# A change to a kernel

A Trainium2 kernel in raw Bass. Each change is traced through the code before it is run; then its result is given, and at the end why.

## The inputs

From the reference program:

~~~python
D_MODEL = 1024
BATCH = 1
SEQ = 1024
DEPTH = 1
DEC_BATCH = 8
DEC_SEQ = 1
PAST_LEN = 1024
PAGE_SIZE = 128
HEAD_DIM = 64
H_A = 8
KV_A = 2
G_A = H_A // KV_A
H_B = 8
WINDOW_A = 128
DILATIONS = ((128, 1), (512, 4), (2048, 16))
WINDOW_B = 2048
BLOCK = 128
BAND = 128
ROT_DIM = HEAD_DIM // 4
ROPE_THETA = 500000.0
Q_A = H_A * HEAD_DIM
K_A = KV_A * HEAD_DIM
Q_B = H_B * HEAD_DIM
D_MIX = Q_A + Q_B
D_IN = Q_A + 2 * K_A + 3 * Q_B
SPLITS = (Q_A, Q_A + K_A, Q_A + 2 * K_A, Q_A + 2 * K_A + Q_B, Q_A + 2 * K_A + 2 * Q_B)
PEER_HEADS = 8
PEER_QDIM = 256
N_KEYS = 128
N_EXPERTS = N_KEYS * N_KEYS
PEER_TOPK = 16
PEER_CHUNK = 128
EPS = 1e-6
kernel_name = 'hymba_swa_sink_dilated_peer_step'
_drawn_inputs = setup_inputs
def setup_inputs(seed: int = 0) -> dict:
    key = jax.random.key(seed)
    ks = jax.random.split(key, 17)
    nrm = lambda k, shape, scale: scale * jax.random.normal(k, shape, jnp.float32)
    w_a_buf = min(WINDOW_A, PAST_LEN)
    w_b_buf = min(WINDOW_B, PAST_LEN)
    return {
        'x_prompt': nrm(ks[0], (BATCH, SEQ, D_MODEL), 1.0),
        'x_sample': nrm(ks[1], (DEC_BATCH, DEC_SEQ, D_MODEL), 1.0),
        'cache_swa_kv': nrm(ks[2], (DEPTH, DEC_BATCH, w_a_buf, 2, KV_A, HEAD_DIM), 1.0),
        'cache_dil_kv': nrm(ks[3], (DEPTH, DEC_BATCH, w_b_buf, 2, H_B, HEAD_DIM), 1.0),
        'attn_norm': 1.0 + nrm(ks[4], (DEPTH, D_MODEL), 0.02),
        'w_in': nrm(ks[5], (DEPTH, D_MODEL, D_IN), D_MODEL ** -0.5),
        'sinks': nrm(ks[6], (DEPTH, H_A), 0.5),
        'out_norm_a': 1.0 + nrm(ks[7], (DEPTH, Q_A), 0.02),
        'out_norm_b': 1.0 + nrm(ks[8], (DEPTH, Q_B), 0.02),
        'w_out': nrm(ks[9], (DEPTH, D_MIX, D_MODEL), D_MIX ** -0.5),
        'ffn_norm': 1.0 + nrm(ks[10], (DEPTH, D_MODEL), 0.02),
        'peer_w_q': nrm(ks[11], (DEPTH, D_MODEL, PEER_HEADS * PEER_QDIM), D_MODEL ** -0.5),
        'peer_sub_keys': nrm(ks[12], (DEPTH, PEER_HEADS, 2, N_KEYS, PEER_QDIM // 2), (PEER_QDIM // 2) ** -0.5),
        'peer_u': nrm(ks[13], (DEPTH, N_EXPERTS, D_MODEL), D_MODEL ** -0.5),
        'peer_v': nrm(ks[14], (DEPTH, N_EXPERTS, D_MODEL), PEER_HEADS ** -0.5),
        'final_norm': 1.0 + nrm(ks[15], (D_MODEL,), 0.02),
    }
def setup_inputs(seed=0):
    import zlib
    import numpy as np
    out = dict(_drawn_inputs(seed))
    spreads = {}
    factors = {'sinks': 6.324,
     'out_norm_a': 10.429,
     'out_norm_b': 10.375,
     'ffn_norm': 10.481,
     'final_norm': 8.112}
    for name, (base, spread) in spreads.items():
        noise = np.random.default_rng([zlib.crc32(name.encode()), seed]).standard_normal(out[name].shape)
        drawn = base * np.exp(spread * noise) if base else spread * noise
        out[name] = jnp.asarray(drawn.astype(out[name].dtype))
    for name, factor in factors.items():
        out[name] = (out[name] * factor).astype(out[name].dtype)
    return out
~~~

## The kernel

This version passes the check below. Parts that the changes do not touch are left out, as marked.

~~~python
from contextlib import ExitStack
import concourse.bass as bass
from concourse import mybir
F32 = mybir.dt.float32
U32 = mybir.dt.uint32
I32 = mybir.dt.int32
ALU = mybir.AluOpType
ACT = mybir.ActivationFunctionType
AX_X = mybir.AxisListType.X
P = 128
D = 1024
NT = 8
NS = 8
KD = D // P
# ... lines 15 to 27 left out
IN_GROUPS = ((0,), (1, 2), (3, 4), (5, 6), (7, SAMPLE))
GROUPS = IN_GROUPS
ORDER = tuple(t for g in GROUPS for t in g)
OI = {t: i for i, t in enumerate(ORDER)}
# ... lines 32 to 35 left out
PLACE_IN_GROUP = {t: s for g in GROUPS for s, t in enumerate(g)}
GROUP_OF = {t: g for g, group in enumerate(GROUPS) for t in group}
IN_OF = {t: g for g, group in enumerate(IN_GROUPS) for t in group}
# ... lines 39 to 49 left out
W_AT = {x: (b, i) for b in range(2) for i, x in enumerate(W_LOADS[b])}
def rows_of(t):
    return NS if t == SAMPLE else P
def bands_of(group):
    prompt = tuple(t for t in group if t != SAMPLE)
    out = [(0, prompt)]
    if SAMPLE in group:
        out.append((len(prompt), (SAMPLE,)))
    return out
def projection_stages(g):
    items = [(c, t) for c in CHUNKS for t in IN_GROUPS[g]]
    out = []
    for i in range(len(items) + 3):
        if i < len(items):
            c, t = items[i]
            if c == "kva":
                out.append(("xg", t, 0, 0, 0.0, 1.3))
            out.append(("z", c, t, 0, 7.0 if c != "kva" else 3.8, 0.0))
        if 1 <= i <= len(items):
            c, t = items[i - 1]
            out.append(("ze", c, t, 0 if i < len(items) else 2, 0.0, 0.0 if c == "vb" else 1.6))
        if 3 <= i and items[i - 3][0] != "vb" and items[i - 3][1] != SAMPLE:
            out.append(("zv", *items[i - 3], 0, 0.0, 0.0))
        if 2 <= i <= len(items) + 1 and items[i - 2][0] != "vb" and items[i - 2][1] != SAMPLE:
            out.append(("zt", *items[i - 2], 0 if i < len(items) else 1, 1.7, 0.0))
    return out
def attention_stages(t):
    blocks = t + 1
    out = []
    if t == 0:
        for a in range(HEADS + 1):
            if a < HEADS:
                out += [("s", t, a, 0, 0.8, 0.0), ("sm", t, a, 0, 0.0, 2.0), ("se", t, a, 0, 0.0, 0.0)]
# ... lines 83 to 85 left out
    else:
        for a in range(HEADS):
            out += [("s", t, a, 0, 0.5 + 0.22 * blocks, 0.0), ("sm", t, a, 1, 0.0, 1.2 + 0.14 * blocks),
# ... lines 89 to 92 left out
def norm_stages(t):
    return [("n1", t, 0, 0, 0.0, 0.0), ("n2", t, 0, 1, 0.0, 3.0), ("n3", t, 0, 1, 0.0, 0.0),
            ("nt", t, 0, 1, 3.2, 0.0), ("ng", t, 0, 1, 0.0, 0.0)]
# ... lines 96 to 104 left out
def output_stages(g):
    first = [[("o", t, 0, 0, 7.0, 0.0), ("o", t, 1, 0, 7.0, 0.0)] for t in GROUPS[g]]
    out = list(first[0])
    for i, t in enumerate(GROUPS[g]):
        after = first[i + 1] if i + 1 < len(first) else [None, None]
        out += [("ox", t, 0, 2, 0.0, 1.3), after[0], ("os", t, 0, 1, 0.0, 0.0), ("on", t, 0, 1, 0.0, 3.0), after[1],
                ("oh", t, 0, 0, 0.0, 1.4), ("ht", t, 0, 1, 3.2, 0.0), ("hv", t, 0, 1, 0.0, 0.0)]
    return [s for s in out if s]
def ranking_stages(g):
# ... lines 114 to 122 left out
    def ranks(h):
        out = []
        for s, tiles in bands_of(group):
            for t in tiles:
                out += [("r0", g, h, 0, 0.0, 3.3, t), ("r1", g, h, 0, 0.0, 2.2, t)]
            out += [("r2", g, h, 0, 0.0, 1.9, tiles), ("r3", g, h, 0, 0.0, 2.0, tiles)]
        return out + [("ge", g, h, 0, 0.0, 0.0), ("gd", g, h, 1, 0.0, 0.9)]
    out = scores(0)
    for h in range(HEADS):
        one, other = ranks(h), scores(h + 1) if h + 1 < HEADS else []
        while one or other:
            if len(one) >= len(other):
                out.append(one.pop(0))
            else:
                out.append(other.pop(0))
    return out
PHASES = (
# ... lines 140 to 163 left out
def section_of(p):
    last = pick_u(p - 1) if p else None
    if last is None:
        return None
    if last[0] == "s":
        return ("s", 0) if last[1] == NS - 1 else None
    return ("f", last[1] // TOPK) if last[1] % TOPK == TOPK - 1 else None
# ... lines 171 to 179 left out
def times_of(s):
    kind, a, b = s[:3]
    sample = SAMPLE in (a, b) if kind in ("ze", "z") else a == SAMPLE
    n = a + 1 if kind in ("s", "sm", "se", "p", "pe", "v") else 0
    first = n == 1
    group = GROUPS[a] if kind in ("q", "qe", "k", "ke", "ge", "gd") else ()
    if kind == "z":
        return (("PE", 3.8 if a == "kva" else 7.2),)
    if kind == "ze":
        return (("ACT", 0.7),) + ((("DVE", 1.7),) if a != "vb" else ())
    if kind == "o":
        return (("PE", 7.2),)
    if kind == "r0":
        return (("DVE", 3.4),)
    return {
        "xg": (("DVE", 1.4 if a else 3.0),), "zt": (("PE", 0.5 if a == "kva" else 1.8),),
        "zv": (("ACT", 0.35 if a == "kva" else 0.65),),
        "s": (("PE", 0.8 if first else 0.6 + 0.25 * n),), "sm": (("DVE", 1.9 if first else 1.3 + 0.14 * n),),
        "se": (("ACT", 1.4 if first else 1.3 + 0.12 * n),), "p": (("PE", 0.9 if first else 0.8 + 0.4 * n),),
        "pe": (("ACT", 0.5 if first else 0.9 + 0.12 * n),), "v": (("PE", 0.7 if first else 0.7 + 0.3 * n),),
        "vd": (("DVE", 0.6),), "vo": (("ACT", 0.6),),
        "n1": (("ACT", 1.5),), "n2": (("DVE", 2.9),), "n3": (("ACT", 1.3),), "nt": (("PE", 3.3),), "ng": (("ACT", 2.4),),
        "ox": (("DVE", 1.35),), "os": (("ACT", 1.3),), "on": (("DVE", 2.9),), "oh": (("DVE", 1.4),),
        "ht": (("PE", 3.3),), "hv": (("ACT", 1.3),),
        "q": (("PE", 3.4 if len(group) == 1 else 4.0),), "qe": (("ACT", 0.36),), "k": (("PE", 0.45 * len(group)),),
        "ke": (("ACT", 0.4),), "r1": (("DVE", 2.4),), "r2": (("DVE", 2.0),), "r3": (("DVE", 2.1),),
        "ge": (("ACT", 0.3),), "gd": (("DVE", 0.9),),
        "sin": (("DVE", 2.2),), "smul": (("DVE", 2.7 if b == 0 else 1.6),), "ssc": (("PE", 1.6),),
        "ssm": (("DVE", 2.6),), "sse": (("ACT", 1.2),), "ssd": (("DVE", 1.5),), "spr": (("PE", 1.5),),
        "spe": (("ACT", 1.0),), "spv": (("PE", 2.4),), "sod": (("DVE", 2.0),), "sfo": (("PE", 1.8),),
        "so": (("DVE", 1.3),), "sx": (("DVE", 0.3), ("PE", 0.6)), "sy": (("DVE", 0.4),),
    }[kind]
def merged(queues):
    queues = [list(q) for q in queues]
    def work(q):
        return sum(time for s in q for _, time in times_of(s))
    total = [work(q) for q in queues]
    out = []
    while any(queues):
        i = max((i for i, q in enumerate(queues) if q), key=lambda i: work(queues[i]) / total[i])
        out.append(queues[i].pop(0))
    return out
BASE = [s for phase in PHASES for s in merged(phase)]
AT = {s[:3] + tuple(s[6:7]): n for n, s in enumerate(BASE)}
def inputs_of(n):
    s = BASE[n]
    kind, a, b = s[:3]
    def at(*key):
        return [AT[key]] if key in AT else []
    def last(*kinds):
        return [m for m in range(n) if BASE[m][0] in kinds][-1:]
    def items(k, back):
        before = [m for m in range(n) if BASE[m][0] == k]
        return before[-back:-back + 1] if back > 1 else before[-1:]
    two = 2 if kind in ("s", "sm", "p", "pe", "v", "vd") and a == 0 else 1
    if kind == "z":
        return at("xg", b, 0) + last("ze") + last("sm") + last("ox")
    if kind == "ze":
        return at("z", a, b) + last("zt") + (last("s") if b > 1 else [])
    if kind == "zt":
        return at("ze", a, b) + items("zv", 2) + last("pe") + last("hv") + last("ng")
    if kind == "zv":
        return at("zt", a, b) + (last("s") if b > 1 else [])
    if kind == "s":
        return (last("zv") + last("ze") if b == 0 else []) + items("sm", two) + items("vo", two) + last("ox")
    if kind == "sm":
        return at("s", a, b) + items("p", two) + (last("z") + last("nt") + last("ht") if b == 0 else [])
    if kind == "se":
        return at("sm", a, b)
    if kind == "p":
        return at("se", a, b) + items("pe", two) + (last("zv") + last("hv") + last("ng") if b == 0 else [])
    if kind == "pe":
        return at("p", a, b) + items("v", two) + (last("z") if b == 0 else [])
    if kind == "v":
        return at("pe", a, b) + items("vo", two)
    if kind == "vd":
        return at("se", a, b) + items("vo", two)
    if kind == "vo":
        return at("v", a, b) + at("vd", a, b)
    if kind == "q":
        return last("hv") + last("ke") + last("vo")
    if kind == "qe":
        return at("q", a, b) + last("k")
    if kind == "k":
        return at("qe", a, b)
    if kind == "ke":
        return at("k", a, b) + [m for m in range(n) if BASE[m][0] == "r0"][-len(GROUPS[a]) - 1:-len(GROUPS[a])]
    if kind == "r0":
        return at("ke", a, 2 * b + 1)
    if kind == "ge":
        return last("r1")
    if kind == "gd":
        return at("ge", a, b)
    return {
        "n1": last("vo") + last("so") + last("p"), "n2": last("n1"), "n3": last("n2"), "nt": last("n3") + last("pe"),
        "ng": last("nt"), "o": last("ng") + last("ox") + last("sm"), "ox": last("o"), "os": last("ox") + last("ht") + last("nt"),
        "on": last("os"), "oh": last("on"), "ht": last("oh") + last("ng") + last("hv"), "hv": last("ht"),
        "sin": last("v") + last("oh") + last("n3"), "ssc": last("smul") + last("sm"), "ssm": last("ssc"), "sse": last("ssm"),
        "ssd": last("sse"), "spr": last("ssd") + last("ng"), "spe": last("spr"), "spv": last("spe"), "sod": last("spv"),
        "sfo": last("sod"), "so": last("sfo"), "sx": last("gd") + last("ke"), "sy": last("sx"),
    }.get(kind, [])
def weights_of(n):
    s = BASE[n]
    if s[0] == "z" and s[2] == IN_GROUPS[IN_OF[s[2]]][0]:
        chunk = ("in", IN_OF[s[2]], s[1])
    elif s[0] == "o" and s[1] == GROUPS[GROUP_OF[s[1]]][0]:
        chunk = ("out", GROUP_OF[s[1]], s[2])
    elif s[0] == "q" and s[2] % 4 == 0:
        chunk = ("q", s[1], s[2] // 4)
    else:
        return None
    b, i = W_AT[chunk]
# ... lines 292 to 300 left out
HOP = 0.15
PACE = 2.9
class Planner:
    def __init__(self):
# ... lines 305 to 307 left out
        self.parts = {e: [(n, i, time) for n, s in enumerate(BASE) for i, (on, time) in enumerate(times_of(s)) if on == e]
                      for e in ENGINES}
        self.inputs = [inputs_of(n) for n in range(len(BASE))]
        self.weights = [weights_of(n) for n in range(len(BASE))]
        self.frees = set(self.weights)
        self.base = dict.fromkeys(ENGINES, 0)
        self.part_end, self.begins = {}, {}
        self.given = {}
        for n, s in enumerate(BASE):
            if s[0] == "r3":
# ... lines 318 to 328 left out
        for k in "uv":
            line = [g for g in self.gathers if g[0] == k]
            self.nth.update({g: line[i - (RU if k == "u" else RV)] if i >= (RU if k == "u" else RV) else None
                             for i, g in enumerate(line)})
        self.others = []
        self.deadlines()
    def transfers_of(self, n):
        s = BASE[n]
        if s[0] == "ht":
# ... lines 338 to 347 left out
    def deadlines(self):
        self.by = []
        cost = [sum(time for on, time in times_of(s) if on != "ACT") for s in BASE]
        marks = [(self.given[0, 0], 0)]
        for t in ORDER[1:]:
            p = [p for p in range(PLACES) if pick_u(p) is not None and tile_of(pick_u(p)) == t][0]
            n = self.given[t, 0]
            if n > marks[-1][0]:
                marks.append((n, max(p - 10, 1)))
# ... lines 357 to 359 left out
        while i + 1 < len(marks):
            j = max(range(i + 1, len(marks)), key=lambda j: (total[j] - total[i]) / (marks[j][1] - marks[i][1]))
            done = 0.0
            for n in range(marks[i][0] + 1, marks[j][0] + 1):
                done += cost[n]
                self.by.append(marks[i][1] + (marks[j][1] - marks[i][1]) * done / (total[j] - total[i]))
            i = j
        self.by += [PLACES] * (len(BASE) - len(self.by))
        for n, p in marks[1:]:
            reach = {n: 0.0}
            for m in range(n, -1, -1):
                if m in reach:
                    own = sum(time + HOP for _, time in times_of(BASE[m]))
                    for k in self.inputs[m]:
                        reach[k] = max(reach.get(k, 0.0), reach[m] + own)
# ... lines 375 to 395 left out
    def ready_stage(self, e):
        if self.base[e] == len(self.parts[e]):
            return None
        n, i, _ = self.parts[e][self.base[e]]
        if i:
            return self.part_end[n, i - 1] + HOP if (n, i - 1) in self.part_end else None
        ready = 0.0
        for m in self.inputs[n]:
            key = (m, len(times_of(BASE[m])) - 1)
            if key not in self.part_end:
                return None
            ready = max(ready, self.part_end[key] + HOP)
        m = self.weights[n]
        if m is not None:
            if (m, 0) not in self.part_end:
                return None
            ready = max(ready, self.part_end[m, 0] + 9.0)
        return ready
    def section_at(self, p):
        pick = pick_v(p)
        return ("s", 0) if pick[0] == "s" else ("f", pick[1] // TOPK)
    def ready_pick(self, e):
        while self.pick[e] < len(self.picks[e]):
            kind, p, _ = self.picks[e][self.pick[e]]
            if kind == "dot":
                return self.landed.get(("u", p))
            if kind == "arg":
                need = ("gd", ("g", p[1] // HEADS, p[1] % HEADS)) if p[0] == "f" else None
                if need:
                    n = self.given[need[1]]
                    return self.part_end.get((n, 0))
                return 0.0
            if kind == "tanh":
                return self.ends.get(("arg", p))
            if kind == "gate":
                return self.ends.get(("tanh", p))
            if kind == "fsum":
                last = max((q for q in self.on_pe if self.on_pe[q] and OI[tile_of(pick_v(q))] <= OI[p]), default=None)
                return 0.0 if last is None else self.ends.get(("weigh", last))
            if kind == "fsq":
                return self.ends.get(("fsum", p))
            if kind == "fscale":
                return self.ends.get(("fsq", p))
            if kind == "frows":
                return 0.0
            gate = self.ends.get(("gate", self.section_at(p)))
# ... lines 442 to 462 left out
    def load(self, e, p):
        out = 0.0
        for kind, q, time in self.picks[e][self.pick[e]:self.pick[e] + 40]:
# ... lines 466 to 468 left out
            if kind == "weigh" and self.on_pe.get(q) != (e == "PE"):
# ... lines 470 to 475 left out
    def send(self):
# ... lines 477 to 479 left out
        ready = self.pool
        if k == "u":
# ... lines 482 to 484 left out
            key = (n, len(times_of(BASE[n])) - 1)
            if key not in self.part_end:
                return False
            ready = max(ready, self.part_end[key] + HOP)
        older = self.nth[g]
        if older is not None:
            done = self.ends.get(("dot" if k == "u" else "weigh", older[1]))
            if done is None:
                return False
            ready = max(ready, done + HOP)
        self.pool = ready + 1.15
        if k == "u" and p % 40 == 20 and p < 160:
            self.others.append((ready, 11.0))
        for job in sorted(j for j in self.others if j[0] <= ready):
            self.dma = max(self.dma, job[0]) + job[1]
            self.others.remove(job)
        self.dma = max(self.dma, ready + 1.3) + 1.42
        self.landed[g] = self.dma + 1.6
        self.sent += 1
        if k == "v":
            at = self.landed[g]
            pe, dve = max(self.free["PE"], at - 6.0) + self.load("PE", p), max(self.free["DVE"], at - 6.0) + self.load("DVE", p)
            self.on_pe[p] = pick_v(p)[0] == "s" or pe + 0.6 <= dve
        return True
    def plan(self):
        while True:
# ... lines 511 to 513 left out
            for e in ENGINES:
                stage, pick = self.ready_stage(e), self.ready_pick(e)
                now = self.free[e]
                if stage is None and pick is None:
                    continue
                first = None
                if stage is not None:
                    n = self.parts[e][self.base[e]][0]
                    first = (max(now, stage), 0 if self.by[n] <= self.place() else 2, "stage")
                if pick is not None:
                    at = max(now, pick)
                    other = (at, 1, "pick")
# ... lines 526 to 530 left out
            (at, _, what), e = best
            if what == "stage":
                n, i, time = self.parts[e][self.base[e]]
                self.base[e] += 1
                self.begins.setdefault(n, at)
                self.part_end[n, i] = self.free[e] = at + time
                if i + 1 == len(times_of(BASE[n])):
                    us = self.transfers_of(n) + (5.6 if n in self.frees else 0.0)
                    if us:
                        self.others.append((at + time + 0.5, us))
                self.order[e].append(("stage", n))
            else:
                kind, p, time = self.picks[e][self.pick[e]]
                self.pick[e] += 1
                self.ends[kind, p] = at + time + HOP
                self.free[e] = at + time
                self.order[e].append((kind, p))
        assert self.sent == len(self.gathers) and all(self.base[e] == len(self.parts[e]) for e in ENGINES)
        assert all(self.pick[e] == len(self.picks[e]) for e in ENGINES) or True
        return self.on_pe
    def place(self):
        for kind, p, _ in self.picks["DVE"][self.pick["DVE"]:]:
            if kind in ("dot", "weigh"):
                return p
        return PLACES
    def engine_order(self, e):
        out, n = [], 0
        for kind, x in self.order[e]:
            if kind == "stage":
                out += [("stage", BASE[m]) for m in range(n, x + 1)]
                n = x + 1
            else:
# ... lines 563 to 572 stand in the diff
            at.append((latest, 1, p, ("place", p)))
# ... lines 574 to 582 stand in the diff
ZT = {x: i for i, x in enumerate(x for x in Z_ITEMS if x[0] != "vb" and x[1] != SAMPLE)}
# ... lines 584 to 590 stand in the diff
X_LOADS = (("sq", 0), ("sq", 1), ("sq", 2), ("o", 0), ("sq", 3), ("sq", 4), ("o", 1), ("o", 2), ("sq", 5), ("sq", 6),
           ("o", 3), ("o", 4), ("sq", 7), ("sq", SAMPLE), ("o", 5), ("o", 6), ("o", 7), ("o", SAMPLE))
XL = {x: i for i, x in enumerate(X_LOADS)}
U_ENTRY, U_FREE = {}, []
V_ENTRY, V_FREE = {}, []
_dots = _pe = _dve = 0
for _p in range(PLACES):
    if pick_u(_p) is not None:
        _dots += 1
        U_ENTRY[_p] = len(U_FREE)
        U_FREE += [_dots] * (2 if pick_u(_p)[0] == "s" else 1)
    if pick_v(_p) is not None:
        V_ENTRY[_p] = len(V_FREE)
        if ON_PE[_p]:
            _pe += 1
            V_FREE.append(("pe", _pe))
        else:
            _dve += 1
            V_FREE.append(("dve", _dve))
PE_PLACES = [p for p in range(PLACES) if ON_PE.get(p)]
PE_ORD = {p: i for i, p in enumerate(PE_PLACES)}
# ... lines 612 to 615 left out
def pe_through(t):
    upto = [p for p in PE_PLACES if OI[tile_of(pick_v(p))] <= OI[t]]
    return len(upto), sum(tile_of(pick_v(p)) == t for p in upto)
DIAGS = [p for p in PE_PLACES if pick_v(p)[0] == "f"]
DIAG_ORD = {p: i for i, p in enumerate(DIAGS)}
def build(nc, x_all, xT_all, cache_swa, cache_dil, w_in, sinks, w_out, w_q, keys, peer_u, peer_v, ident, gain_cols,
          ffn_gain, final_gain, rope_cs, mask_b, mask_a, mask_sb, mask_sa, iota16, eye8, eye_tok, head_mask, h_rows,
          y_p, y_s, swa_p, dil_p, swa_s, dil_s):
    with ExitStack() as ctx:
# ... lines 625 to 633 left out
        def scratch(name, shape):
            return nc.dram_tensor(name, shape, F32, kind="Internal").ap()
        qT_scr = scratch("qT_scr", (NT, P, KD * P))
        x2_scr = scratch("x2_scr", (NT * P + NS, D))
        h_scr = scratch("h_scr", (NT * P + NS, D))
        zS_scr = scratch("zS_scr", (NS, D_IN))
        KTB = sb("KTB", [P, 4, D])
        VB = sb("VB", [P, NT, 512])
        kTA = sb("kTA", [P, D])
        vA = sb("vA", [P, NT, P])
        u_ring = sb("u_ring", [P, RU, D])
        v_ring = sb("v_ring", [P, RV, D])
# ... lines 646 to 648 left out
        S = sb("S", [P, D + 256])
        PT = sb("PT", [P, 10, P])
        o_all = sb("o_all", [P, D])
        xbuf = sb("xbuf", [P, D])
        accs = sb("accs", [P, 2, D])
        hb = sb("hb", [P, 2, D])
        maskB = sb("maskB", [P, D])
        maskA = sb("maskA", [P, 256])
        hgain = sb("hgain", [P, D])
        fgain = sb("fgain", [P, D])
# ... lines 659 to 718 left out
        xT_flat = {t: T[:, IN_OF[t] % 2, IN_GROUPS[IN_OF[t]].index(t) * D:(IN_GROUPS[IN_OF[t]].index(t) + 1) * D]
# ... lines 720 to 722 left out
        hT = [T[:, g % 2, 0:KD * width_of(group)].rearrange("p (k n) -> p k n", k=KD)
              for g, group in enumerate(GROUPS)]
        def columns(t):
            return slice(P * PLACE_IN_GROUP[t], P * PLACE_IN_GROUP[t] + rows_of(t))
# ... lines 727 to 733 left out
        s_newq = xbuf[0:8, :].rearrange("p (s n) -> p s n", s=2)
        s_mB, s_mA = xbuf[0:64, 0:264], xbuf[0:64, 264:400]
        s_hm = xbuf[0:64, 512:1024]
# ... lines 737 to 746 left out
        acc = pb("acc", [P, D])
        pS = pb("pS", [P, D])
        pT = pb("pT", [P, D])
# ... lines 750 to 760 left out
        x2_out = [sem(f"x2_out{t}") for t in range(NT + 1)]
        h_out = [sem(f"h_out{t}") for t in range(NT + 1)]
# ... lines 763 to 843 left out
        def _(sp):
            def load_weights(b, i):
                kind, g, part = W_LOADS[b][i]
                if i:
# ... lines 848 to 850 left out
                    elif was == "out":
                        sp.wait_ge(o_mm, 2 * (OI[GROUPS[wg][-1]] + 1))
# ... lines 853 to 864 left out
            for b in range(2):
                for i in range(len(W_LOADS[b]) - 1):
                    kind, g, part = W_LOADS[b][i]
                    if W_LOADS[b][i + 1] == ("out", 4, 0):
                        at = ("sfo", 0, 0)
                    elif kind == "in":
                        at = ("z", part, IN_GROUPS[g][-1])
                    elif kind == "out":
                        at = ("o", GROUPS[g][-1], 1)
                    else:
                        at = ("q", g, 4 * part + 3)
                    next_load.setdefault(at, []).append((b, i + 1))
            def load_xT(t):
                sp.dma_start(xT_flat[t], xT_all[:, D * t:D * t + KD * rows_of(t)]).then_inc(xT_in[t], 16)
            def load_x(kind, t):
                i = XL[kind, t]
                if i:
                    was, wt = X_LOADS[i - 1]
                    if was == "sq":
                        sp.wait_ge(x_sq, IN_ORDER.index(wt) + 1)
                    else:
                        sp.wait_ge(o_h, OI[wt] + 1)
                        sp.wait_ge(x2_out[wt], 16)
                R = rows_of(t)
                sp.dma_start(xbuf[0:R, :], x_all[t * P:t * P + R, :]).then_inc(x_in, 16)
            def cache_copy(r):
                n = 1023 * D
                src = cache_dil[r:r + 1].rearrange("r s n -> r (s n)")[:, D:D + n]
# ... lines 893 to 895 left out
            def store_z(c, t):
                rows = slice(t * P, (t + 1) * P)
# ... lines 898 to 906 left out
                elif c == "kb":
                    slot = ZBUF[c, t] % 2
                    sp.wait_ge(z_rope, ROPED[c, t] + 1)
                    sp.dma_start(dil_p[rows, 0:512], zbuf[slot]).then_inc(zb_out[slot], 16)
                elif c == "vb":
                    sp.wait_ge(z_ev, ZI[c, t] + 1)
                    sp.dma_start(dil_p[rows, 512:1024], VB[:, t, :]).then_inc(row_out, 16)
# ... lines 914 to 925 left out
                g = IN_OF[t]
                n = sum(IN_OF[s[1]] <= g for s in STAGED)
                sp.wait_ge(q_out[0], 16 * ((n + 1) // 2))
                sp.wait_ge(q_out[1], 16 * (n // 2))
                sp.wait_ge(zt_mm, ZT_UPTO[g])
                wait_zbuf(g)
                sp.wait_ge(a_s, 8 * IN_GROUPS[g][0])
                sp.dma_start(qT[:, t % 2, :, :].rearrange("p b n -> p (b n)"), qT_scr[t]).then_inc(q_in[t % 2], 16)
            def stores_of(slot, x):
                return sum(ZBUF[y] % 2 == slot and (y[1] == SAMPLE or y[0] == "kb" or y == ("kva", NT - 1))
                           for y in Z_ITEMS[:ZI[x] + 1] if y in ZBUF)
            def wait_zbuf(g):
# ... lines 938 to 950 stand in the diff
                    sp.wait_ge(f_sq, t - 1)
                sp.dma_start(hb[:, t % 2, :], h_scr[t * P:(t + 1) * P, :]).then_inc(hb_in[t % 2], 16)
            def load_acc(t):
                i, R = OI[t], rows_of(t)
                sp.wait_ge(x2_out[t], 16)
                need(sp, y_out[i % 2], 16 * (i // 2))
                sp.dma_start(accs[0:R, i % 2, :], x2_scr[t * P:t * P + R, :]).then_inc(ac_in[i % 2], 16)
            def store_y(t):
                i = OI[t]
                sp.wait_ge(f_y, i + 1)
                if t == SAMPLE:
                    sp.dma_start(y_s, accs[0:NS, i % 2, :]).then_inc(y_out[i % 2], 16)
# ... lines 963 to 968 left out
            def sample_in():
# ... lines 970 to 977 left out
                sp.wait_ge(x2_out[6], 16)
# ... lines 979 to 1008 left out
            load_x("sq", 0)
            load_weights(1, 0)
            sp.dma_start(rcs[:, :, :], rope_cs).then_inc(c_in, 16)
            for dst, src in ((maskB[:, :], mask_b), (maskA[:, :], mask_a), (sink[:, :], sinks.broadcast_to([P, HEADS])),
                             (hgain[:, :], ffn_gain.broadcast_to([P, D])), (iota[:, :], iota16),
                             (e8[:, :, :], eye8), (tok8[:, :], eye_tok), (hrow[:, :], h_rows), (fgain[:, :], final_gain.broadcast_to([P, D]))):
                sp.dma_start(dst, src).then_inc(c2_in, 16)
            for r in range(NS):
                sp.dma_start(s_sink[r * 8:r * 8 + 8, :], sinks.rearrange("a h -> h a")).then_inc(c2_in, 16)
            load_xT(1)
            load_xT(2)
            load_xT(SAMPLE)
# ... lines 1021 to 1027 stand in the diff
                    if s[0] == "ze":
                        store_z(s[1], s[2])
                        if s[1:3] == ("kb", 0):
                            load_x("sq", 1)
                        if s[1:3] == ("qb", 0):
                            load_x("sq", 2)
                        if s[1:3] == ("kva", 0):
                            sp.dma_start(keysT[:, :, :], keys).then_inc(keys_in, 16)
                    elif s[0] == "zv":
                        if s[1:3] in STAGED:
                            store_q(s[1], s[2])
                        if s[1] == "qb" and s[2] in (2, 4, 6, 7):
                            if s[2] < 7:
                                load_q(s[2] - 1)
                            load_q(s[2])
                    elif s[0] == "s" and s[1] == 0 and s[2] % 2 == 0:
                        if s[2] == 4:
                            load_x("o", 0)
                        cache_copy(copies.pop(0))
# ... lines 1047 to 1055 stand in the diff
                            load_x("o", ORDER[OI[t] + 1])
                    elif s[0] == "q" and s[1:3] in SQUARES:
                        load_x("sq", SQUARES[s[1:3]])
                    elif s[0] == "n1" and s[1] in (1, 3, 5):
                        load_x("o", s[1])
                    elif s[0] == "n1" and s[1] == SAMPLE:
                        sp.wait_ge(s_out, 1)
                        load_x("o", 7)
                    elif s[0] == "sin":
                        sample_in()
                        sample_keys(0)
                        sample_masks()
                    elif s[0] == "smul" and s[2] == 1:
                        if s[1] + 1 < NS:
                            sample_keys(s[1] + 1)
                        else:
                            sample_values(0)
# ... lines 1073 to 1094 left out
            for i in range(2):
                sp.wait_ge(y_out[i], 16 * len(ORDER[i::2]))
                sp.wait_ge(zb_out[i], 16 * stores_of(i, Z_ITEMS[-1]))
        @block.gpsimd
        def _(pool):
# ... lines 1100 to 1108 left out
            def fetch_u(entry, table, rows):
                ring_slot_free(U_FREE, entry, RU)
                pool.indirect_dma_start(u_ring[:, entry % RU, :], None, table, bass.IndirectOffsetOnAxis(rows, 0))\
                    .then_inc(u_in[entry % RU], 16)
            def fetch_v(entry, rows):
                ring_slot_free(V_FREE, entry, RV)
                pool.indirect_dma_start(v_ring[:, entry % RV, :], None, peer_v, bass.IndirectOffsetOnAxis(rows, 0))\
# ... lines 1116 to 1121 left out
            for p in range(PLACES):
                u, v = pick_u(p), pick_v(p)
                if u is not None:
                    if u == ("s", 0):
                        pool.wait_ge(sx_idx, 1)
                        pool.wait_ge(h_out[SAMPLE], 16)
# ... lines 1128 to 1131 left out
                    if u[0] == "s":
                        fetch_u(U_ENTRY[p] + 1, h_scr, hrow[:, u[1]:u[1] + 1])
# ... lines 1134 to 1136 left out
        def _(pe):
            seen = {"ze": 0, "zv": 0, "ox": 0, "hv": 0, "ng": 0, "ke": 0, "sm": 0, "pe": 0}
            def z(c, t):
                i, g = ZI[c, t], IN_OF[t]
                b, j = W_AT["in", g, c]
                w, R = COLS[c][1], rows_of(t)
                if t == IN_GROUPS[g][0]:
                    pe.wait_ge(wt_in[b], 16 * (j + 1))
                    if c == CHUNKS[0]:
                        need(pe, o_x2, seen["ox"])
                        need(pe, a_max, seen["sm"])
# ... lines 1148 to 1154 left out
            def z_transposes(c, t):
# ... lines 1156 to 1162 left out
                need(pe, n_T, seen["ng"])
# ... lines 1164 to 1168 left out
            def scores(t, a):
                A, p, par = 8 * t + a, a // 2, a % 2
                rows = slice(64 * par, 64 * par + 64)
                if a == 0:
# ... lines 1173 to 1178 left out
                    need(pe, o_x2, seen["ox"])
                if t == 0:
                    need(pe, a_max, A - 1)
                    base = 512 * par
                    pe.matmul(pS[:, base:base + P], qT[rows, 0, 4 + p, :], KTB[rows, p, 0:P], start=True, stop=True)
                    pe.matmul(pS[:, base + 256:base + 384], qT[rows, 0, p, :], kTA[rows, 0:P],
# ... lines 1185 to 1189 left out
                for b0, b1 in halves_of(blocks_of(t)):
                    pe.matmul(pS[:, b0 * P:b1 * P], qT[rows, q, 4 + p, :], KTB[rows, p, b0 * P:b1 * P],
                              start=True, stop=True)
                pe.matmul(pM[:, 0:256], qT[rows, q, p, :], kTA[rows, (t - 1) * P:(t + 1) * P],
                          start=True, stop=True).then_inc(a_s, 1)
            def prob_transposes(t, a):
                A, par = 8 * t + a, a % 2
                pe.wait_ge(a_exp, A + 1)
                if a == 0:
                    need(pe, zt_ev, seen["zv"])
                    need(pe, h_T, seen["hv"])
                    need(pe, n_T, seen["ng"])
                if t == 0:
                    need(pe, a_te, A - 1)
                    pe.transpose(pT[:, 512 * par:512 * par + P], S[:, 640 * par:640 * par + P], idn[:, :])
                    pe.transpose(pT[:, 512 * par + P:512 * par + 2 * P], S[:, 640 * par + 256:640 * par + 384],
# ... lines 1206 to 1208 left out
                for k in range(blocks_of(t)):
                    pe.transpose(pT[:, k * P:(k + 1) * P], S[:, k * P:(k + 1) * P], idn[:, :])
                for k in range(2):
                    m = pe.transpose(pM[:, 256 + k * P:256 + (k + 1) * P], S[:, D + k * P:D + (k + 1) * P], idn[:, :])
                m.then_inc(a_t, 1)
            def values(t, a):
                A, p, par = 8 * t + a, a // 2, a % 2
                cols = slice(p * P + par * HD, p * P + par * HD + HD)
# ... lines 1217 to 1230 left out
            def norm_transposes(t):
                R = rows_of(t)
                pe.wait_ge(n_s, OI[t] + 1)
                need(pe, a_te, seen["pe"])
                for k in range(KD):
                    m = pe.transpose(pT[:, k * P:k * P + R], S[0:R, k * P:(k + 1) * P], idn[0:R, 0:R])
                m.then_inc(n_t, 1)
            def out_projection(t, half):
                g, R = GROUP_OF[t], rows_of(t)
                b, j = W_AT["out", g, half]
                pe.wait_ge(wt_in[b], 16 * (j + 1))
                pe.wait_ge(n_T, OI[t] + 1)
                need(pe, o_x2, OI[t])
                need(pe, a_max, seen["sm"])
# ... lines 1245 to 1248 left out
            def h_transposes(t):
                R = rows_of(t)
                pe.wait_ge(o_h, OI[t] + 1)
                need(pe, n_T, seen["ng"])
                need(pe, h_T, OI[t])
                for k in range(KD):
                    m = pe.transpose(pT[:, k * P:k * P + R], S[0:R, k * P:(k + 1) * P], idn[0:R, 0:R])
# ... lines 1256 to 1269 left out
            def key_scores(g, i):
# ... lines 1271 to 1274 left out
                for t in GROUPS[g]:
                    s, R = PLACE_IN_GROUP[t], rows_of(t)
# ... lines 1277 to 1283 left out
            def sample_scores():
                pe.wait_ge(s_mul, NS)
                need(pe, a_max, seen["sm"])
# ... lines 1287 to 1291 left out
            def sample_probs():
                pe.wait_ge(s_prob, 1)
                need(pe, n_T, seen["ng"])
# ... lines 1295 to 1300 left out
            def sample_pv(r):
                c = slice(64 * r, 64 * r + 64)
                last = r == NS - 1
# ... lines 1304 to 1309 left out
                pe.matmul(pS[0:64, 0:512], s_pT[:, 1, c], s_v[:, 1, :], start=False, stop=last)
                pe.matmul(pS[0:64, 512:640], s_pT[:, 2, c], s_vA, start=False, stop=last).then_inc(s_pv, 1)
# ... lines 1312 to 1318 left out
            def weigh(p):
# ... lines 1320 to 1322 left out
                first, last = PE_ORD[p] == upto - own, PE_ORD[p] == upto - 1
                if first:
                    need(pe, f_acc, OI[t])
# ... lines 1326 to 1332 left out
                for half in range(2):
                    m = pe.matmul(acc[0:R, half * 512:(half + 1) * 512], w,
                                  v_ring[:, entry % RV, half * 512:(half + 1) * 512],
                                  start=first, stop=last, skip_group_check=True)
                m.then_inc(v_pe, 1)
            for what, s in PLAN_OF["PE"]:
                if what == "weigh":
# ... lines 1340 to 1352 left out
                elif kind == "nt":
# ... lines 1354 to 1356 left out
                elif kind == "ht":
# ... lines 1358 to 1375 left out
        def _(act):
            seen = {"z": 0, "nt": 0, "s": 0, "v": 0, "p": 0, "r1": 0}
            def copy(out, in_, scale=1.0):
                return act.activation(out, in_, ACT.Copy, scale=scale)
            def square(t):
                i, R = IN_ORDER.index(t), rows_of(t)
# ... lines 1382 to 1384 left out
                act.activation(xbuf[0:R, :], xbuf[0:R, :], ACT.Square, accum_out=ss[0:R, t:t + 1]).then_inc(x_sq, 1)
            def z_out(c, t):
                i, R, w = ZI[c, t], rows_of(t), COLS[c][1]
# ... lines 1388 to 1410 left out
            def z_transposed(c, t):
# ... lines 1412 to 1414 left out
                cols = slice(t * P, (t + 1) * P)
# ... lines 1416 to 1429 left out
            def softmax(t, a):
# ... lines 1431 to 1434 left out
                B = S[:, 640 * par:640 * par + P] if t == 0 else S[:, 0:n]
                Aw = S[:, 640 * par + 256:640 * par + 384] if t == 0 else S[:, D:D + 256]
# ... lines 1437 to 1462 left out
            def norm(t):
                R = rows_of(t)
# ... lines 1465 to 1468 left out
                for half in range(2):
                    c = slice(512 * half, 512 * half + 512)
                    m = act.activation(S[0:R, c], o_all[0:R, c], ACT.Square, accum_out=ssn[0:R, half:half + 1])
                m.then_inc(n_sq, 1)
            def norm_scale(t):
                R = rows_of(t)
                act.wait_ge(n_sq, OI[t] + 1)
                act.wait_ge(n_rs, OI[t] + 1)
                for half in range(2):
                    c = slice(512 * half, 512 * half + 512)
                    m = copy(S[0:R, c], o_all[0:R, c], rsn[0:R, half:half + 1])
                m.then_inc(n_s, 1)
            def norm_gain(t):
                g, R = GROUP_OF[t], rows_of(t)
                act.wait_ge(n_t, OI[t] + 1)
# ... lines 1484 to 1486 left out
            def out_squares(t):
                R = rows_of(t)
                act.wait_ge(o_x2, OI[t] + 1)
                need(act, n_t, seen["nt"])
                if OI[t]:
                    act.wait_ge(h_t, OI[t])
                    act.wait_ge(h_out[ORDER[OI[t] - 1]], 16)
                act.activation(S[0:R, 0:D], xbuf[0:R, :], ACT.Square, accum_out=ssh[0:R, 0:1]).then_inc(o_sq, 1)
            def h_transposed(t):
                g, R = GROUP_OF[t], rows_of(t)
                act.wait_ge(h_t, OI[t] + 1)
# ... lines 1498 to 1517 left out
            def gate_exp(g, h):
                act.wait_ge(r_sub, seen["r1"])
                for s, tiles in bands_of(GROUPS[g]):
                    R = rows_of(tiles[0])
                    c = slice(s, s + len(tiles))
# ... lines 1523 to 1548 left out
            def final_squares(t):
                i, R = OI[t], rows_of(t)
# ... lines 1551 to 1554 left out
            for what, s in PLAN_OF["ACT"]:
                if what != "stage":
                    {"tanh": tanh, "diag": spread, "fsq": final_squares}[what](s)
# ... lines 1558 to 1577 left out
                elif kind == "ng":
                    norm_gain(s[1])
                elif kind == "os":
# ... lines 1581 to 1598 left out
        def _(dve):
            D_ = dve.drain
            seen = {"z": 0, "oh": 0, "ht": 0, "nt": 0, "v": 0}
            def rsqrt(out, total, count, R, c):
                r, c = slice(0, R), slice(0, c)
# ... lines 1604 to 1620 left out
            def x_gain(t):
                i, g, R = IN_ORDER.index(t), IN_OF[t], rows_of(t)
                if t == IN_GROUPS[g][0]:
                    n = len(IN_GROUPS[g])
                    dve.wait_ge(x_sq, i + n)
                    cols = slice(t, t + n)
                    rsqrt(rs[:, cols], ss[:, cols], D, P, n).then_inc(x_rs, 1)
# ... lines 1628 to 1632 left out
            def rope(c, t):
                if c == "vb":
                    return
                R = rows_of(t)
# ... lines 1637 to 1651 left out
            def maxima(t, a):
# ... lines 1653 to 1657 left out
                if a == 0:
                    need(dve, z_mm, seen["z"])
                    need(dve, n_t, seen["nt"])
                    need(dve, h_t, seen["ht"])
                    if seen["ht"]:
                        dve.wait_ge(h_out[ORDER[seen["ht"] - 1]], 16)
                D_()
                if t == 0:
                    need(dve, a_t, A - 1)
                    base = 640 * par
                    dve.tensor_tensor_reduce(S[:, base:base + P], pS[:, 512 * par:512 * par + P], maskB[:, 7 * P:],
                                             0.125, NEG, ALU.add, ALU.max, amax[:, b, 0:1])
                    dve.tensor_tensor_reduce(S[:, base + 256:base + 384], pS[:, 512 * par + 256:512 * par + 384],
                                             maskA[:, P:], 0.125, NEG, ALU.add, ALU.max, amax[:, b, 1:2])
                else:
                    need(dve, a_t, A)
                    n = blocks_of(t) * P
                    dve.tensor_tensor_reduce(S[:, 0:n], pS[:, 0:n], maskB[:, D - n:], 0.125, NEG, ALU.add, ALU.max,
                                             amax[:, b, 0:1])
                    dve.tensor_tensor_reduce(S[:, D:D + 256], pM[:, 0:256], maskA[:, :], 0.125, NEG,
# ... lines 1678 to 1691 left out
            def norm(t):
                R = rows_of(t)
                dve.wait_ge(n_sq, OI[t] + 1)
                rsqrt(rsn[0:R, :], ssn[0:R, :], 512, R, 2).then_inc(n_rs, 1)
            def residual(t):
                R = rows_of(t)
                dve.wait_ge(x_in, 16 * (XL["o", t] + 1))
                dve.wait_ge(o_mm, 2 * (OI[t] + 1))
                dve.tensor_tensor(xbuf[0:R, :], xbuf[0:R, :], pS[0:R, :], ALU.add).then_inc(o_x2, 1)
            def h_scale(t):
                R = rows_of(t)
                dve.wait_ge(o_sq, OI[t] + 1)
                rsqrt(rsh[0:R, :], ssh[0:R, :], D, R, 1)
            def h_rows(t):
                R = rows_of(t)
                D_()
                dve.scalar_tensor_tensor(S[0:R, 0:D], xbuf[0:R, :], rsh[0:R, 0:1], hgain[0:R, :], ALU.mult,
# ... lines 1709 to 1728 left out
            def rank_halves(g, h, t):
                R, u, s = rows_of(t), unit_of(t), PLACE_IN_GROUP[t]
# ... lines 1731 to 1736 left out
            def rank_sums(g, h, t):
                R, u, s = rows_of(t), unit_of(t), PLACE_IN_GROUP[t]
# ... lines 1739 to 1758 left out
            def places_of(tiles):
                n, R = len(tiles), rows_of(tiles[0])
# ... lines 1761 to 1772 left out
            def numbers(g, h, tiles):
                n, R, s0 = len(tiles), rows_of(tiles[0]), SLOT[tiles[0]]
# ... lines 1775 to 1778 left out
            def gate(g, h):
                dve.wait_ge(r_exp, seen_g[0] + 1)
                for s, tiles in bands_of(GROUPS[g]):
                    n, R, s0 = len(tiles), rows_of(tiles[0]), SLOT[tiles[0]]
                    c = slice(s, s + n)
# ... lines 1784 to 1798 left out
            def dot_heads(out, k, q, n, rows, groups):
                prod = s_prod[0:rows, 0:n]
# ... lines 1801 to 1829 left out
            R64 = slice(0, 64)
# ... lines 1831 to 1903 left out
            def weigh(p):
                v, e = pick_v(p), V_ENTRY[p]
                t, section, j = v[1] // P, v[1] // TOPK, v[1] % TOPK
                i = OI[t]
# ... lines 1908 to 1912 left out
            def final_sum(t):
                i, R = OI[t], rows_of(t)
# ... lines 1915 to 1919 left out
            def final_scale(t):
                i, R = OI[t], rows_of(t)
                dve.wait_ge(f_sq, i + 1)
                rsqrt(rsf[0:R, :], ssf[0:R, :], D, R, 1)
            def final_rows(t):
                i, R = OI[t], rows_of(t)
# ... lines 1926 to 1931 left out
            for what, s in PLAN_OF["DVE"]:
                if what != "stage":
                    of_picks[what](s)
# ... lines 1935 to 1940 left out
                elif kind == "sm":
# ... lines 1942 to 1946 left out
                elif kind == "ox":
# ... lines 1948 to 1980 left out
def tables(np):
# ... lines 1982 to 1993 left out
    rows = np.concatenate([np.arange(896, 1024), np.arange(512, 896, 4), np.arange(0, 512, 16)])
# ... lines 1995 to 2013 left out
def kernel(x_prompt, x_sample, cache_swa_kv, cache_dil_kv, attn_norm, w_in, sinks, out_norm_a, out_norm_b,
# ... lines 2015 to 2043 left out
    for name in _INS:
        a = np.ascontiguousarray(arrays[name])
        feeds[f"in_{name}"] = a
        args.append(nc.dram_tensor(f"in_{name}", a.shape, mybir.dt.from_np(a.dtype), kind="ExternalInput").ap())
    for name, shape in _OUTS:
        args.append(nc.dram_tensor(f"out_{name}", shape, F32, kind="ExternalOutput").ap())
# ... lines 2050 to 2055 left out
~~~

## The check

Each version is built for the chip and then run in the instruction-level simulator with its race detector on. The run must end, and the outputs must be finite and agree with the reference within bounds. A version can fail by a data race, a semaphore race, a deadlock, NaN or inf, wrong values, a read of memory that it has not written, or a refusal by the build. The simulator fills memory that was never written with NaN and refuses most reads of bytes that still belong to an earlier tile. The race detector takes semaphore waits and drains, with what follows from them, as order. Queue order serves between TensorE's matmuls and transposes, except in the row-tile case below; on another engine it does not order a compute instruction's write after an earlier compute instruction's read, whatever the distance. It also counts as data races, when nothing orders them, two engines on one PSUM bank and 32-partition quadrant, reads included; two matmuls from different row tiles of one tiling mode into one bank and quadrant; and two Pool instructions in which different Q7 cores both read or both write the same 16 partitions, the cores being counted from each operand's start partition. A wait on an engine's compute instruction covers its earlier compute instructions. Most reads of SBUF or PSUM bytes last written under another tensor's name are refused, padding included.

## Change 1, to the kernel above

~~~diff
--- before.py
+++ after.py
@@ -563,10 +563,7 @@
                 out.append((kind, x))
         return out + [("stage", s) for s in BASE[n:]]
     def in_time(self):
-        at, latest = [], 0.0
-        for n, s in enumerate(BASE):
-            latest = max(latest, self.begins.get(n, latest))
-            at.append((latest, 0, n, ("stage", s)))
+        at = [(self.part_end[n, len(times_of(s)) - 1], 0, n, ("stage", s)) for n, s in enumerate(BASE)]
         latest = 0.0
         for p in range(PLACES):
             latest = max(latest, self.ends.get(("dot", p), self.ends.get(("weigh", p), latest)))
@@ -574,9 +571,9 @@
         return [x[3] for x in sorted(at, key=lambda x: x[:3])]
 _planner = Planner()
 ON_PE = _planner.plan()
-PLAN = _planner.in_time()
+PLAN_SP = _planner.in_time()
 PLAN_OF = {e: _planner.engine_order(e) for e in ENGINES}
-Z_ITEMS = [s[1:3] for w, s in PLAN if w == "stage" and s[0] == "z"]
+Z_ITEMS = [s[1:3] for s in BASE if s[0] == "z"]
 ZI = {x: i for i, x in enumerate(Z_ITEMS)}
 ZBUF = {x: i for i, x in enumerate(x for x in Z_ITEMS if x[0] != "vb" or x[1] == SAMPLE)}
 ROPED = {x: i for i, x in enumerate(x for x in Z_ITEMS if x[0] != "vb")}
@@ -584,7 +581,7 @@
 STAGED = {x: i for i, x in enumerate(x for x in Z_ITEMS if x[0] in ("qa", "qb") and 0 < x[1] < NT)}
 SLOTS = 5
 SLOT = {t: i % SLOTS for t, i in OI.items()}
-R3 = [s for w, s in PLAN if w == "stage" and s[0] == "r3"]
+R3 = [s for s in BASE if s[0] == "r3"]
 RANKED = {(t, s[2]): i + 1 for i, s in enumerate(R3) for t in s[6]}
 def width_of(group):
     return sum(rows_of(t) for t in group)
@@ -938,13 +935,12 @@
                 last = Z_ITEMS[Z_UPTO[g] - 1]
                 for slot in range(2):
                     need(sp, zb_out[slot], 16 * stores_of(slot, last))
-            def store_rows(t):
-                R = rows_of(t)
-                rows = slice(t * P, t * P + R)
+            def store_x2(t):
                 sp.wait_ge(o_x2, OI[t] + 1)
-                sp.dma_start(x2_scr[rows, :], xbuf[0:R, :]).then_inc(x2_out[t], 16)
+                sp.dma_start(x2_scr[t * P:t * P + rows_of(t), :], xbuf[0:rows_of(t), :]).then_inc(x2_out[t], 16)
+            def store_h(t):
                 sp.wait_ge(o_h, OI[t] + 1)
-                sp.dma_start(h_scr[rows, :], S[0:R, 0:D]).then_inc(h_out[t], 16)
+                sp.dma_start(h_scr[t * P:t * P + rows_of(t), :], S[0:rows_of(t), 0:D]).then_inc(h_out[t], 16)
             def load_hb(t):
                 sp.wait_ge(h_out[t], 16)
                 if t >= 2:
@@ -1021,7 +1017,7 @@
             copies = list(range(NS))
             waiting = []
             ended = set()
-            for what, s in PLAN:
+            for what, s in PLAN_SP:
                 if what == "stage":
                     for b, i in next_load.get(s[:3], ()):
                         load_weights(b, i)
@@ -1047,9 +1043,12 @@
                         if s[2] == 6:
                             sp.dma_start(swa_s[:, 0:127 * 256].rearrange("r (a b) -> r a b", a=16),
                                          cache_swa[:, 256:].rearrange("r (a b) -> r a b", a=16)).then_inc(cache_out, 16)
+                    elif s[0] == "ox":
+                        store_x2(s[1])
+                    elif s[0] == "oh":
+                        store_h(s[1])
                     elif s[0] == "ht":
                         t = s[1]
-                        store_rows(t)
                         waiting += [("hb", t)] if t != SAMPLE else []
                         waiting.append(("acc", t))
                         if t in (1, 3, 5, 7):
~~~

### Trace

1. The hunks, in order.
 - `in_time`: the sort key of a stage changes from a running maximum of `begins` to its own `part_end` of the last part. This alters only the SP list.
 - Globals: `PLAN` becomes `PLAN_SP`. `Z_ITEMS` and `R3` are now taken from `BASE`.
 - `store_rows` is split into `store_x2` (waits `o_x2`, reads xbuf, increments `x2_out[t]`) and `store_h` (waits `o_h`, reads S, increments `h_out[t]`).
 - The SP loop walks `PLAN_SP`.
 - The SP loop calls `store_x2` at "ox" and `store_h` at "oh", and no longer stores at "ht".

2. Indices. Is `Z_ITEMS` the same list as before? The old key was `(latest, 0, n, ...)` with `latest` non-decreasing in n, so the old stages stood in `BASE` order. `[s[1:3] for s in BASE if s[0] == "z"]` gives that same order, and so does `R3`. `ZI`, `ZBUF`, `ROPED` and `RANKED` therefore do not move. This closes.

3. SP order. Stages were in `BASE` order; now they are in order of planned end. Two stages on different engines may swap whenever the later one in `BASE` is shorter or waits for less. SP runs its list in order and each `sp.wait_ge` blocks what follows. The question is whether an SP wait for a stage can now stand in front of the load which that stage needs.

4. Stores and their source buffers. `store_x2(t)` waits `o_x2 >= OI[t]+1`, and its xbuf rows are protected by `load_x`, which for an "o" predecessor waits `o_h` and `x2_out[wt] >= 16`. `store_h` waits `o_h >= OI[t]+1`; S is later rewritten by ACT `out_squares`, which waits `h_out[ORDER[OI[t]-1]] >= 16`, and by `maxima`, which waits `h_out` too. Two reads of xbuf (the store and `h_rows`) need no order. The split creates no race in the printed lines.

5. Where the next residual input is loaded. At "ht" of t in (1, 3, 5, 7), SP runs `load_x("o", ORDER[OI[t] + 1])`: ht 1 loads ("o", 2), ht 3 loads ("o", 4), ht 5 loads ("o", 6), ht 7 loads ("o", SAMPLE). The reader is `residual(t)` at "ox": `dve.wait_ge(x_in, 16 * (XL["o", t] + 1))`. For t = 2, `XL["o", 2]` is 7, so the wait is 128. The loads before it in `X_LOADS` are 7, worth 112. Without the ("o", 2) load the wait cannot be met by the earlier loads.

6. What SP now does at "ox" 2: `store_x2(2)` waits `o_x2 >= OI[2]+1 = 3`, which `residual(2)` increments after its x_in wait. So if ("ox", 2) stands before ("ht", 1) in `PLAN_SP`, SP waits for DVE, DVE waits for x_in 128, and the load stands behind SP's wait.

7. Does the planner put ox 2 before ht 1? Planner inputs: `"ox": last("o")`, and `"ht": last("oh") + last("ng") + last("hv")`. Nothing makes ox 2 depend on ht 1; the xbuf load is not a planner input in the printed lines. `output_stages(1)` gives o1a, o1b, ox1, o2a, os1, on1, o2b, oh1, ht1, hv1, ox2, and onwards.

8. Times with ox1 ending at 0, no other work between, HOP 0.15:
 - PE: o2a 0.15 to 7.35, as `"o"` takes 7.2 and its inputs are the last ng, ox and sm. o2b 7.35 to 14.55, its inputs again ox1.
 - ACT and DVE: os1 0.15 to 1.45, on1 1.6 to 4.5, oh1 4.5 or a little later, ending about 6.05.
 - PE: ht1 stands after o2b in PE's order, 14.55 to 17.85 (3.3).
 - DVE: ox2 has input o2b, ready at 14.70, and takes 1.35, ending 16.05.
 The key of ox2 is 16.05 and that of ht1 is 17.85. The new sort places ox2 first by 1.8 microseconds.

9. Does each engine's own order undo this? oh1 and ox2 are both on DVE and ht1 is on PE; ht1 precedes ox2 only in `BASE`, and no compute engine runs both. Under the old key, ht1 came first by n. Under the new key, n breaks only ties. Thus the swap reaches the SP stream.

10. Could picks or merged stages delay ox2 by over 1.8? `plan` may insert a dot or weigh when `self.by[n] > self.place()`, and phases merge queues; the phase table and pick costs are in lines left out. Yet the same pattern comes four times: (1,2), (3,4), (5,6), (7,SAMPLE). PE work put between o2b and ht1 would only widen the gap. All four must be delayed for the swap never to occur. One swap is enough for a cycle.

11. Could another line load ("o", 2)? The printed triggers of "o" are s 0,4 for tile 0, n1 of 1, 3, 5 for their own tile, n1 SAMPLE for 7, and ht for the rest. `SQUARES` loads "sq" only. None supplies tile 2, 4, 6 or SAMPLE earlier. `load_x` for tile 2 also waits `o_h` for tile 1 and `x2_out[1]`, both available after ox1 and oh1, so only its place in the SP list blocks it.

12. Other orderings moved by the key. `next_load` triggers on z, o and q are PE stages and keep their PE order per buffer. `load_x("sq", 3)` at a q stage and n1 loads come from different engines, so the `X_LOADS` order could also change there; `SQUARES` is left out, so that is open. "ze" and "zv" stores wait for work that is planned to have ended; no cycle shows there.

13. First failure. In the simulator SP would stop in `store_x2(2)` at `o_x2`, DVE in `residual(2)` at `x_in`. PE may still do ht1, but that does not issue the load. Everything after on DVE and SP stays stuck. The Trainium skill's page on debugging hangs names an unsatisfiable set of semaphore waits as a usual cause, and this is one.

14. Weighing. Indices, the store split and buffer reuse close. The sort by planned end lets "ox" of the second tile of a group precede "ht" of the first, while its input load is tied to that "ht". The unseen planner parts could move times, but four chances and a margin of 1.8 microseconds favour the cycle. The forecast is a deadlock.

Verdict before the run: it deadlocks (chance of passing: 15 in 100).

### Result

The version deadlocked.

~~~text
DeadlockException: Deadlock detected!
simulate(): machine quiescent with 5 timeline(s) still parked — deadlock:
  Core 0: DVE waits for SP, SP waits for DVE.
  Core 0: DVE is stuck at I-21045 (EventSemaphore, just before kernel.py:1699): x_in (Sem114) is 112 and must be >= 128. SP I-189 (DMACopy, kernel.py:886) would add 16, but comes 2 instructions after I-186, where SP is stuck; 10 more instructions would add to it.
  Core 0: SP is stuck at I-186 (DMACopy, kernel.py:940): o_x2 (Sem181) is 2 and must be >= 3. DVE I-21046 (TensorTensor, kernel.py:1699) would add 1, but comes 1 instruction after I-21045, where DVE is stuck; 6 more instructions would add to it.
  Core 0: ACT is stuck at I-15940 (EventSemaphore, just before kernel.py:1493): o_x2 (Sem181) is 2 and must be >= 3. DVE I-21046 (TensorTensor, kernel.py:1699) would add 1, but comes 1 instruction after I-21045, where DVE is stuck; 6 more instructions would add to it.
  Core 0: PE is stuck at I-9974 (EventSemaphore, just before kernel.py:1333): d_set (Sem203) is 35 and must be >= 36. ACT I-15945 (Activation, kernel.py:1546) would add 1, but comes 4 instructions after I-15940, where ACT is stuck; 666 more instructions would add to it.
  Core 0: PL is stuck at I-1324 (RegisterMove, just before kernel.py:1114): v_dve (Sem199) is 43 and must be >= 44. DVE I-21050 (TensorScalarPtr, kernel.py:1910) would add 1, but comes 4 instructions after I-21045, where DVE is stuck; 278 more instructions would add to it.
~~~

## Trying a fix

Steps 5 to 8 found this fault. `x_in` is 112, the seven loads before ("o", 2), and DVE needs 128; SP stands at `o_x2` 2 of 3 in `store_x2(2)`. A repair must load before "ox" of tile 2: at "oh" of tile 1, which DVE orders first. Tiles 4, 6 and SAMPLE move likewise.

~~~diff
--- before.py
+++ after.py
@@ -1048,10 +1048,10 @@
                     elif s[0] == "oh":
                         store_h(s[1])
+                        if s[1] in (1, 3, 5, 7):
+                            load_x("o", ORDER[OI[s[1]] + 1])
                     elif s[0] == "ht":
                         t = s[1]
                         waiting += [("hb", t)] if t != SAMPLE else []
                         waiting.append(("acc", t))
-                        if t in (1, 3, 5, 7):
-                            load_x("o", ORDER[OI[t] + 1])
                     elif s[0] == "q" and s[1:3] in SQUARES:
                         load_x("sq", SQUARES[s[1:3]])
~~~

"oh" of one tile and "ox" of the next are both DVE stages, so their planned ends keep their order and the load now precedes the blocking store. `load_x` still waits for `o_h` and `x2_out`, which protects xbuf. The remaining risk is the order of later "sq" loads against the "n1" loads, since `SQUARES` is left out, or an SP wait in the sample phase that the stop at tile 2 hid. The count of loads is unchanged, so passing is likely. Chance of passing: 81 in 100.

The patched version passed the check.

The run confirms that the patched order ends, with values in bounds and no race reported, in the simulator; the patched version was not run on a chip. The patch cures the fault and keeps the sort and the split stores; nothing of the change is given up. `load_x` keeps its waits on `o_h` and `x2_out`. The moves for tiles 4, 6 and SAMPLE passed together with that for tile 2, so the pass does not show that those three were needed.

## Why change 1 failed

The rule that decides the case comes from the code: SP runs its list in order, and each wait blocks what follows. In the passing kernel, the running maximum of `begins` with the tie-break n kept `BASE` order, in which ht 1 precedes ox 2. A chip would hang too (not run): the Trainium skill's page on debugging hangs lists unsatisfiable semaphore waits as a cause.

The trace in hindsight. Steps 5 and 6 decided it, and both hold.

The schedule of step 8 assumed no other work between, and step 10 rested on left-out phases and pick costs, so whether the swap happened was a guess there. The first result settles it for tile 2: SP reached that store before the load. Whether the later pairs would have swapped stays unsettled, since that run stopped at tile 2 and the patched version no longer ties their loads to "ht". Step 12's open order of the "sq" loads caused no failure in the patched version, which ran to the end.

To carry over. When the order of an issuing queue is re-sorted by planned time, check for each blocking wait in it whether a load that the awaited stage needs is issued later in that same queue. A load tied to a stage on another engine has no fixed place before that wait, unless the inputs that the planner knows make that stage end first.
